# A change to a kernel

A Trainium2 kernel in raw Bass. Each change is traced through the code before it is run; then its result is given, and at the end why.

## The inputs

From the reference program:

~~~python
D_MODEL = 1024
BATCH = 1
SEQ = 256
DEPTH = 4
N_MIXERS = 3
HEAD_DIM = 64
N_HEADS = 12
MIX_WIDTH = N_HEADS * HEAD_DIM
N_MEM = 256
N_MEM_HEADS = 4
MEM_WIDTH = N_MEM_HEADS * HEAD_DIM
ROPE_DIM = HEAD_DIM // 4
ROPE_THETA = 500000.0
POS_OFFSET_RANGE = 8192
IDX_HEADS = 8
IDX_DIM = 64
TOPK_MAX = 256
QBLOCK_A = 64
DIL_PAIRS = ((128, 1), (512, 4), (2048, 16))
B_GROUP_HEADS = 4
B_V_DIM = MIX_WIDTH // B_GROUP_HEADS
MOBA_BLOCK = 256
MOBA_TOPK = 3
QBLOCK_C = 16
D_FF = -(-8 * D_MODEL // (3 * 256)) * 256
ALPHA = (2 * DEPTH) ** 0.25
BETA = (8 * DEPTH) ** -0.25
LN_EPS = 1e-5
WIDTH_A = 3 * MIX_WIDTH + IDX_HEADS * IDX_DIM + IDX_HEADS + IDX_DIM + MEM_WIDTH
WIDTH_BC = 3 * MIX_WIDTH + MEM_WIDTH
DEPTH_2 = 2
RW_HEADS = 8
RW_HEAD = 64
RW_DIM = RW_HEADS * RW_HEAD
RW_LORA_W = 64
RW_LORA_A = 64
RW_LORA_G = 128
RW_SPLITS = [RW_DIM, 2 * RW_DIM, 3 * RW_DIM, 3 * RW_DIM + RW_LORA_W,
             3 * RW_DIM + RW_LORA_W + RW_LORA_A]
SG_GROUPS = 4
SG_CHUNK = 128
def setup_inputs(seed=0):
    out = dict(first_inputs(seed))
    for name, value in second_inputs(seed + 1).items():
        if name != "x":
            out[name + "_2"] = value
    return out
def setup_inputs(seed=0):
    import zlib
    import numpy as np
    out = dict(_drawn_inputs(seed))
    spreads = {}
    factors = {'mem_ln_g': 8.0,
     'mem_ln_b': 5.239,
     'idx_kn_g': 6.04,
     'idx_kn_b': 8.0,
     'rw_w2_2': 8.0,
     'rw_a0_2': 2.786,
     'rw_k_k_2': 6.945,
     'rw_k_a_2': 4.851,
     'rw_gn_g_2': 8.0,
     'rw_gn_b_2': 8.0,
     'sg_ln_g_2': 8.0,
     'sg_ln_b_2': 8.0,
     'mla_q_norm_2': 8.0,
     'mla_kv_norm_2': 8.0,
     'moe_b_group_2': 8.0,
     'moe_b_expert_2': 8.0}
    for name, (base, spread) in spreads.items():
        noise = np.random.default_rng([zlib.crc32(name.encode()), seed]).standard_normal(out[name].shape)
        drawn = base * np.exp(spread * noise) if base else spread * noise
        out[name] = jnp.asarray(drawn.astype(out[name].dtype))
    for name, factor in factors.items():
        out[name] = (out[name] * factor).astype(out[name].dtype)
    return out
~~~

## The kernel

This version passes the check below. Parts that the changes do not touch are left out, as marked.

~~~python
import math
from contextlib import ExitStack, contextmanager
import numpy as np
import concourse.bass as bass
from concourse import mybir
ALU = mybir.AluOpType
ACT = mybir.ActivationFunctionType
AX = mybir.AxisListType
F32 = mybir.dt.float32
I32 = mybir.dt.int32
U32 = mybir.dt.uint32
P = 128
D = 1024
SEQ = 256
NT = SEQ // P
# ... lines 16 to 45 left out
GROUPS, PER_GROUP = 4, 8
EXPERTS = GROUPS * PER_GROUP
MOE_FF = 512
TOGETHER = 4
# ... lines 50 to 58 stand in the diff
SECOND_LAYERS = DEPTH_2
ROOTS = NT * (1 + 2 * FIRST_LAYERS + len(range(0, FIRST_LAYERS, 3)) + 3 * SECOND_LAYERS
              + 3 * len(range(0, SECOND_LAYERS, 2)) + len(range(1, SECOND_LAYERS, 2)))
# ... lines 62 to 69 left out
CONST_PARTS = [("ident", P), ("causal", NT * SEQ), ("dilated", 3 * NT * SEQ), ("inv_freq", ROPE_HALF),
               ("rw_masks", 4 * P), ("rw_levels", 6 * P), ("rw_chunk", 2), ("sg_mask", P),
               ("rope2_cos", NT * 16), ("rope2_sin", NT * 16), ("numbers", EXPERTS), ("places", PLACES), ("one", P),
# ... lines 73 to 85 left out
        at, n = CONST_AT[name]
# ... lines 87 to 113 left out
class Tally:
    def __init__(self, sem, ahead=0):
        self.sem = sem
        self.n = -ahead
        self.turn = None
    def skip(self, k=1):
        self.n += k
    def next(self, k=1):
        self.n += k
        return self.value()
# ... lines 124 to 126 left out
    def value(self):
        if self.turn is None:
            return self.n
        i, per = self.turn
# ... lines 131 to 133 left out
def rounds(eng, count, per):
    first = {t: t.n for t in per}
    with eng.Fori(0, count) as i:
        for t, k in per.items():
            t.turn = (i, k)
        yield i
        for t, k in per.items():
            assert t.n - first[t] == k, (t.sem, t.n - first[t], k)
            t.turn = None
            t.n = first[t] + k * count
def chunks_of(width):
    return [(c, min(512, width - c)) for c in range(0, width, 512)]
def build(nc, A, out):
    ctx = ExitStack()
    with ctx:
        def sem(name):
            return ctx.enter_context(nc.semaphore(name))
        def psum(name, banks):
            return ctx.enter_context(nc.psum_tensor(name, [P, banks, 512], F32))
        ring = ctx.enter_context(nc.sbuf_tensor("ring", [P, RING, SLOT], F32))
        x = ctx.enter_context(nc.sbuf_tensor("x", [P, NT, D], F32))
        ident = ctx.enter_context(nc.sbuf_tensor("ident", [P, P], F32))
        causal = ctx.enter_context(nc.sbuf_tensor("causal", [P, NT, SEQ], F32))
        small = ctx.enter_context(nc.sbuf_tensor("small", [P, 128], F32))
# ... lines 158 to 164 stand in the diff
            assert offset + n <= ARENA, (offset, dims)
            v = arena[:, offset:offset + n]
            if len(dims) == 1:
                return v
            names = "abcde"[:len(dims)]
            return v.rearrange(f"p ({' '.join(names)}) -> p {' '.join(names)}",
                               **dict(zip(names, dims)))
# ... lines 172 to 174 left out
        PROJ = 6144
        projA = at(PROJ, NT, WIDTH_A)
        projBC = at(PROJ, NT, WIDTH_BC)
        unit_gap = PROJ + NT * WIDTH_BC
# ... lines 179 to 193 left out
        idx_relu = at(ATT + 2048, 2, 2, SEQ)
        idx_score = at(ATT + 1024, NT, SEQ)
        ki2 = at(ATT, NT, 2, DH)
# ... lines 197 to 204 stand in the diff
        group_hot = at(GATE + 224, NT, GROUPS)
        group8 = at(GATE + 240, NT, 8)
        top8 = at(GATE + 256, NT, 8)
        router = at(GATE + 272, NT, 16)
        hot = at(GATE + 304, NT, EXPERTS)
        numbers = at(GATE + 368, EXPERTS)
        chosen = at(GATE + 400, NT, COLUMNS)
        place_of = at(GATE + 480, NT, COLUMNS)
        late_gates = at(GATE + 560, NT, EXPERTS)
        most = at(GATE + 624, 8)
        places = at(GATE + 640, PLACES)
        PAIR = GATE + 768
        rowsT = at(PAIR, KD, P)
        pair_silu = at(PAIR + 1024, MOE_FF)
        pair_h = at(PAIR + 1536, MOE_FF)
        pair_hT = at(PAIR + 2048, 4, P)
        spreadT = at(PAIR + 2560, NT, P)
        pair_y = at(PAIR + 2816, D)
        gathering = at(PAIR + 3840, NT, P)
# ... lines 224 to 229 stand in the diff
        rw_G = at(RW + 2048, RW_HEADS, 4 * P)
        shifted = [at(RW + 2048, NT, 256)] + [at(RW + 2560 + 1024 * n, NT, 512) for n in range(2)]
        shifted_values = [at(4096, 512), at(RW + 12288, 512)]
# ... lines 233 to 277 left out
        top_score = small[:, 88:96]
        angle = small[:, 96:112].rearrange("p (t f) -> p t f", t=NT)
        turns = small[:, 112:128].rearrange("p (t f) -> p t f", t=NT)
# ... lines 281 to 287 stand in the diff
        tr_full, tr_done = sem("tr_full"), sem("tr_done")
        ln_done = sem("ln_done")
        y_taken = sem("y_taken")
# ... lines 291 to 303 left out
        selected, selection_used = sem("selected"), sem("selection_used")
        x_ordered = sem("x_ordered")
        pair_out, combined, y_added = sem("pair_out"), sem("combined"), sem("y_added")
# ... lines 307 to 309 left out
        rest_silu = [sem(f"rest_silu{n}") for n in range(SECOND_LAYERS)]
        rest_hidden = [sem(f"rest_hidden{n}") for n in range(SECOND_LAYERS)]
# ... lines 312 to 321 left out
        units_gated, tile_ready = sem("units_gated"), sem("tile_ready")
        y_read = sem("y_read")
        dve_step = sem("dve_step")
# ... lines 325 to 330 stand in the diff
            return [(t, k) for t in range(NT) for k in range(NT) if k <= t or not causal_pair]
        def logit_columns(t, causal_pair):
            lo = t * (P if causal_pair else SEQ)
            return slice(lo, lo + (P * (t + 1) if causal_pair else SEQ))
        def turned_columns(k, causal_pair):
            return slice(k * SEQ, 384 if causal_pair and k else k * SEQ + SEQ)
# ... lines 337 to 340 left out
        def unit_columns(t, g=None):
            n = P * (t + 1)
            lo = 3 * P * t
            return slice(lo, lo + 3 * n) if g is None else slice(lo + n * g, lo + n * g + n)
# ... lines 345 to 348 left out
        def _(sp):
            free = Tally(slots_used, ahead=RING)
            place = [0]
            def slot():
                if free.due():
                    sp.wait_ge(slots_used, free.value())
                s = place[0] % RING
                place[0] += 1
                return s
            def load(s, lo, hi, src):
                dst = ring[:, s, lo:hi]
                if len(src.shape) == 3:
                    dst = dst.rearrange("p (k n) -> p k n", k=src.shape[1])
                sp.dma_start(dst, src).then_inc(slot_full[s], 16)
            def load_chunk(w, c, n, per=4):
                K = w.shape[0]
                per = min(per, K // P)
# ... lines 366 to 371 left out
            def load_units_out(w):
                def halves(s, u, c):
                    for e in range(2):
                        src = w[384 * u + 192 * e:384 * u + 192 * e + 192, c:c + 512].rearrange("(j r) n -> r j n", r=64)
                        place_at = UNIT_ORDER.index(3 * u) % 4
                        dst = ring[64 * e:64 * e + 64, s, 512 * place_at:512 * (place_at + 3)].rearrange("p (j n) -> p j n", j=3)
                        sp.dma_start(dst, src).then_inc(slot_full[s], 16)
# ... lines 379 to 402 left out
            def load_moe(layer):
                s = slot()
                v = ring[:, s, 0:KD * 36].rearrange("p (k n) -> p k n", k=KD)
                for lo, hi, name in ((0, GROUPS, "moe_w_group_2"), (GROUPS, 36, "moe_w_expert_2")):
                    sp.dma_start(v[:, :, lo:hi], A[name][layer].rearrange("(k p) n -> p k n", p=P)).then_inc(slot_full[s], 16)
                load(s, 512, 516, rows(A["moe_b_group_2"][layer]))
                load(s, 516, 548, rows(A["moe_b_expert_2"][layer]))
                lo, hi = CONST_AT[ROUTER_PARTS[0]][0], sum(CONST_AT[ROUTER_PARTS[-1]])
                load(s, ROUTER_CONST, ROUTER_CONST + hi - lo, A["consts"][:, lo:hi])
                def pieces(e, order):
                    for name in ("moe_w_gate_2", "moe_w_up_2"):
                        for k in range(2):
# ... lines 415 to 425 stand in the diff
                with sp.If(overflow):
                    sp.wait_ge(slots_used, place[0])
                    with rounds(sp, EXPERTS, {t_added: 1}) as i:
                        sp.wait_ge(rest_added[layer], t_added.next())
                        for n, src in enumerate(pieces(i, "(k p) n -> p k n")):
                            dst = ring[:, n, :].rearrange("p (k n) -> p k n", k=src.shape[1])
                            sp.dma_start(dst, src).then_inc(rest_loaded[layer], 16)
                    sp.wait_ge(rest_added[layer], t_added.next())
# ... lines 434 to 436 left out
            sp.dma_start(ident[:, :], const("ident")).then_inc(x_loaded, 16)
            sp.dma_start(x[:, :, :], A["x"][0].rearrange("(t p) d -> p t d", p=P)).then_inc(x_loaded, 16)
            sp.dma_start(memrows, A["mem"][0].rearrange("(t p) d -> p t d", p=P)).then_inc(input_loaded, 16)
            sp.dma_start(causal[:, :, :].rearrange("p t k -> p (t k)"), const("causal")).then_inc(input_loaded, 16)
            sp.dma_start(inv_freq, const("inv_freq")).then_inc(input_loaded, 16)
            sp.dma_start(ints[:, 0:NT].bitcast(I32), A["positions"]).then_inc(input_loaded, 16)
# ... lines 443 to 468 left out
            for layer in range(SECOND_LAYERS):
                j = layer // 2
                if layer % 2 == 0:
# ... lines 472 to 481 left out
                    sp.dma_start(ring[0:64, s, 0:512], A["rw_w2_2"][j]).then_inc(slot_full[s], 16)
                    sp.dma_start(ring[64:128, s, 0:512], A["rw_a2_2"][j]).then_inc(slot_full[s], 16)
# ... lines 484 to 528 left out
            sp.wait_ge(ln_done, NT * LAYER_NORMS)
            sp.dma_start(out[0].rearrange("(t p) d -> p t d", p=P), x[:, :, :]).then_inc(out_written, 16)
            sp.wait_ge(out_written, 16)
        @block.tensor
        def _(pe):
            full = [Tally(s) for s in slot_full]
            place = [0]
            t_proj = Tally(proj_done, ahead=2)
            t_tr = Tally(tr_done, ahead=2)
# ... lines 538 to 543 left out
            t_h = Tally(h_done)
            t_gu_free = Tally(h_done, ahead=2)
            t_y = Tally(y_added)
            t_taken = Tally(y_taken)
            t_selected, t_out = Tally(selected), Tally(pair_out)
            t_gm = Tally(gm_done, ahead=2)
            t_vec, t_act = Tally(vec_for_pe), Tally(act_for_pe)
            tr_items = [0]
            lin_items = [0]
            pairs_done = [0]
            def slot(loads=1):
                s = place[0] % RING
                place[0] += 1
                pe.wait_ge(slot_full[s], full[s].next(16 * loads))
                return s
# ... lines 559 to 563 left out
            def output_linear(srcT, free_slots=0, between=None, order=tuple(range(KD)), stored=None, placed=tuple(range(KD)), loads=1):
                w = []
                waited = set()
                for t in range(NT):
# ... lines 568 to 570 left out
                    for c in range(2):
                        for i, b in enumerate(order):
# ... lines 573 to 583 left out
                            if free_slots:
                                last.then_inc(slots_used, 1)
                                free_slots -= 1
                            if t == NT - 1 and i % 4 == 3:
                                last.then_inc(slots_used, 1)
# ... lines 589 to 592 left out
            def linear_by_tile(srcT, K, widths, between, told_apart=False):
# ... lines 594 to 609 left out
                for i, (pair, n, w) in enumerate(head):
                    for k in range(kt):
                        last = mm(lin[:, pair + 1, 0:n], srcT[:, k, P:2 * P], w[k // 4][:, k % 4, :], start=k == 0, stop=k == kt - 1)
                        if not told_apart:
                            if k % 4 == 3:
                                last.then_inc(slots_used, 1)
                        elif k == kt - 1:
                            last.then_inc(lin_full, 1)
                        elif i == 1 and k == 0:
                            last.then_inc(slots_used, kt // 4)
            def linear_chunk(srcT, K, n, after_each=None):
                kt = K // P
                per = min(4, kt)
# ... lines 623 to 626 left out
                for k0 in range(0, kt, per):
                    s = slot()
                    w = ring[:, s, 0:per * n].rearrange("p (k n) -> p k n", k=per)
                    for t in range(NT):
# ... lines 631 to 633 left out
                        if t == NT - 1:
                            last.then_inc(slots_used, 1)
# ... lines 636 to 640 left out
            def next_memory_kv(between):
# ... lines 642 to 654 left out
                last.then_inc(slots_used, 1)
            def transposes(pieces, free_slots=0):
                b = tr_items[0] % 2
                tr_items[0] += 1
                if t_tr.due():
                    pe.wait_ge(tr_done, t_tr.value())
                for j, src in enumerate(pieces):
# ... lines 662 to 664 left out
                    elif free_slots:
                        ins.then_inc(slots_used, 1)
# ... lines 667 to 677 left out
            def await_transposes():
                pe.wait_ge(tr_done, tr_items[0])
# ... lines 680 to 703 left out
            def attend_pairs(pairs, between=None, banks_free=None):
                base, count = pairs_done[0], len(pairs)
                pairs_done[0] += count
                def logits(i):
                    j = base + i
                    parts, _, causal_pair = pairs[i]
# ... lines 710 to 732 left out
                def values(i):
                    j = base + i
                    _, v, causal_pair = pairs[i]
# ... lines 736 to 801 left out
            def ffn():
                def gate_and_up(u):
                    gate, up = slot(), slot()
                    for f in range(2):
                        if t_gu_free.due():
                            pe.wait_ge(h_done, t_gu_free.value())
                        for s, lo in ((gate, 0), (up, SEQ)):
# ... lines 809 to 812 left out
                            if f == 1:
                                last.then_inc(slots_used, 1)
# ... lines 815 to 823 left out
                for u in range(FFN_UNITS):
# ... lines 825 to 828 left out
                    if u < FFN_UNITS - FFN_HELD:
                        w = down_rows()
                        for f in range(2):
                            pe.wait_ge(h_done, t_h.next())
                            for t in range(NT):
                                last = products(u, w, f, t)
                        last.then_inc(slots_used, 1)
                held = range(FFN_UNITS - FFN_HELD, FFN_UNITS)
                rows = {}
                for u in held:
                    rows[u] = down_rows()
                    for f in range(2):
                        pe.wait_ge(h_done, t_h.next())
                        last = products(u, rows[u], f, 0)
                last.then_inc(pe_for_vec, 1)
                for u in held:
# ... lines 845 to 848 left out
                    last.then_inc(slots_used, 1)
            def linear_columns(srcT, chunks, between=None, inside=None):
                for c in range(chunks):
# ... lines 852 to 858 left out
                    for blk in range(4):
# ... lines 860 to 865 left out
                        for k in range(KD):
                            last = mm(o, w[k // 4][:, k % 4, blk * P:(blk + 1) * P], srcT[:, k, :], start=k == 0, stop=k == KD - 1)
                            if blk == 3 and k % 4 == 3:
                                last.then_inc(slots_used, 1)
            def mixer_ab():
# ... lines 871 to 913 left out
                def decays(t, freed):
                    upto, strict = ring[:, const, P:2 * P], ring[:, const, 0:P]
                    ins = mm(lin[:, 3, :], upto, rw_rate[t])
                    if freed:
                        ins.then_inc(slots_used, freed)
# ... lines 919 to 922 left out
                pe.wait_ge(slot_full[const], full_const.n + 16)
# ... lines 924 to 933 left out
                for t in range(NT):
# ... lines 935 to 965 left out
                    for level in range(1, 6):
                        for g in range(2):
                            pe.wait_ge(vec_for_pe, t_vec.next(1 if level == 1 or g == 0 else 2))
                            for h in halves[g]:
                                last = mm(lin[:, g, h % 4 * P:(h % 4 + 1) * P], rw_BT[level % 2][:, h, :], rw_X[:, h, :])
                                if t + h == 0 and level == 2:
                                    last.then_inc(slots_used, 10)
# ... lines 973 to 1029 left out
            def mla():
# ... lines 1031 to 1036 left out
                def columns_of_heads(w, width, first, free_slots=0):
                    for c in range(2):
                        pair = pair_of_banks()
                        for blk in range(4):
                            o = lin[:, pair + blk // 2, blk % 2 * SEQ:(blk % 2 + 1) * SEQ]
                            for k in range(2):
                                for e in range(2):
                                    lo = (2 * (4 * c + blk) + e) * width
                                    last = mm(o[64 * e:64 * e + 64, :], w[k][:, lo:lo + 64], latentT[:, first + k, :], start=k == 0, stop=k == 1)
                                    if free_slots:
                                        last.then_inc(slots_used, free_slots)
# ... lines 1048 to 1085 left out
                first = attend_pairs(pairs)
                output_linear(mixT, stored={b: (pair_stored, first + 1 + b) for b in range(KD)})
            def memory_attention(layer):
# ... lines 1089 to 1102 left out
                first = t_pv.n + 4
# ... lines 1104 to 1113 left out
            def moe(layer):
# ... lines 1115 to 1128 left out
                mm(sco[:, 1, 0:COLUMNS], earlier, chosen[:, 0, :])
                mm(sco[:, 1, 64:64 + COLUMNS], every, chosen[:, 0, :], stop=False)
                mm(sco[:, 1, 64:64 + COLUMNS], earlier, chosen[:, 1, :], start=False)
                mm(sco[:, 1, 128:128 + COLUMNS], every, chosen[:, 0, :], stop=False)
                mm(sco[:, 1, 128:128 + COLUMNS], every, chosen[:, 1, :], start=False).then_inc(slots_used, 1)
                banks = [tr_items[0] % 2, 1 - tr_items[0] % 2]
# ... lines 1135 to 1140 stand in the diff
                        for k in range(4):
                            for t in range(NT):
                                last = mm(trp[:, banks[half], k * P:(k + 1) * P], moe_x[:, t, half, k, :], gathering[:, t, :],
                                          start=t == 0, stop=t == NT - 1)
                        last.then_inc(tr_full, 1)
                def combine(t):
                    for n in range(2):
                        last = mm(lin[:, 2 * (1 - t) + n, :], spreadT[:, t, :], pair_y[:, n * 512:(n + 1) * 512])
# ... lines 1149 to 1171 stand in the diff
                        for f in range(2):
# ... lines 1173 to 1186 stand in the diff
                                    last = mm(lin[r, n, :], pair_hT[:, 2 * half + f, r], wd[:, f, n * 512:(n + 1) * 512],
                                              start=half + f == 0, stop=half + f == 2)
                                    if f + n == 2:
                                        last.then_inc(slots_used, 1)
                                    elif half + f + n == 0 and r == expert_rows[0]:
# ... lines 1192 to 1206 stand in the diff
                with pe.If(overflow):
                    pe.wait_ge(y_added, t_y.value())
                    with rounds(pe, EXPERTS, {t_loaded: 96, t_hidden: 4, t_added: 1}):
                        pe.wait_ge(rest_loaded[layer], t_loaded.next(96))
                        for f in range(4):
                            for slots, lo in (((0, 1), 0), ((2, 3), SEQ)):
                                for k in range(KD):
                                    wk = ring[:, slots[k // 4], :].rearrange("p (k n) -> p k n", k=4)
# ... lines 1215 to 1217 left out
                            pe.wait_ge(rest_hidden[layer], t_hidden.next())
# ... lines 1219 to 1231 left out
            for layer in range(FIRST_LAYERS):
# ... lines 1233 to 1307 left out
                if kind == 1:
# ... lines 1309 to 1312 left out
                    first = attend_pairs(mem_pairs, lambda: unit_values(0, lin[:, 2:4, :], proj), lambda: pe.wait_ge(unit_stored, 1))
# ... lines 1314 to 1317 left out
                else:
                    first = attend_pairs(mem_pairs + pairs, last_chunk)
# ... lines 1320 to 1330 left out
            for layer in range(SECOND_LAYERS):
# ... lines 1332 to 1348 left out
                if layer + 1 < SECOND_LAYERS:
                    even_lin()
                    pe.wait_ge(y_added, t_y.n - 1)
# ... lines 1352 to 1358 left out
        def _(act):
            used = Tally(slots_used)
            t_tr, t_smax, t_pt, t_pv = Tally(tr_full), Tally(smax_done), Tally(pt_full), Tally(pv_full)
            t_dots, t_added = Tally(dots_full), Tally(score_added, ahead=2)
            t_gu, t_h = Tally(gu_full), Tally(h_done, ahead=2)
            t_vec, t_pe = Tally(vec_for_act), Tally(pe_for_act)
            t_lin = Tally(lin_full)
            tr_items = [0]
# ... lines 1367 to 1373 left out
            def evacuate_chunks(K, chunks, dst):
                for lo, n in chunks:
                    act.wait_ge(slots_used, used.next(max(1, K // 512)))
# ... lines 1377 to 1381 left out
            def evacuate_transposes(dst, rows=P, scale=1.0):
                b = tr_items[0] % 2
                tr_items[0] += 1
                act.wait_ge(tr_full, t_tr.next())
                shape = dst.shape
# ... lines 1387 to 1452 left out
            def ffn():
                for u in range(FFN_UNITS):
                    for f in range(2):
                        if f == 0:
                            act.wait_ge(gu_full, t_gu.next())
                        else:
                            act.wait_ge(slots_used, used.next(2))
                        if t_h.due():
                            act.wait_ge(h_done, t_h.value())
                        nc.scalar.activation(silu_g[:, f, :], sco[:, f, 0:SEQ], ACT.Silu).then_inc(silu_done, 1)
# ... lines 1463 to 1549 left out
            def evacuate_columns(dst, chunks, scale=1.0):
                for c in chunks:
                    act.wait_ge(slots_used, used.next(2))
# ... lines 1553 to 1557 left out
            def mla():
                def evacuate_full(dst, scale=1.0):
# ... lines 1560 to 1563 left out
                    src = lin[:, pair:pair + 2, :]
                    if dst.shape[1] == 4:
                        src = src.rearrange("p a (b c) -> p (a b) c", b=2)
                    nc.scalar.activation(dst, src, ACT.Copy, scale=scale).then_inc(proj_done, 1)
# ... lines 1568 to 1600 left out
            def moe(layer):
                used.skip(1)
# ... lines 1603 to 1611 left out
                banks = [tr_items[0] % 2, 1 - tr_items[0] % 2]
                def gathered():
                    for half in range(2):
                        act.wait_ge(tr_full, t_tr.next())
# ... lines 1616 to 1622 stand in the diff
                    act.wait_ge(tr_full, t_tr.next())
# ... lines 1624 to 1633 stand in the diff
                with act.If(overflow):
# ... lines 1635 to 1641 stand in the diff
                proj = projA if kind == 0 else projBC
                chunks = FIRST_CHUNKS[kind]
                even_lin()
                evacuate_chunks(D, chunks[:3], proj)
                if layer == 0:
                    used.skip(1)
# ... lines 1648 to 1724 left out
        def _(pool):
# ... lines 1726 to 1734 left out
        def _(dve):
            used = Tally(slots_used)
# ... lines 1737 to 1742 left out
            t_gu, t_silu, t_h = Tally(gu_full), Tally(silu_done), Tally(h_done)
            t_root = Tally(root_done)
            t_gm, t_gm_done = Tally(gm_full), Tally(gm_done)
            t_y = Tally(y_added)
            t_taken = Tally(y_taken)
            t_combined, t_selection = Tally(combined), Tally(selection_used)
# ... lines 1749 to 1751 left out
            ring_fill = [0] * RING
            place = [0]
            def passed(n, loads=1):
                for _ in range(n):
                    ring_fill[place[0] % RING] += 16 * loads
                    place[0] += 1
                used.skip(n)
            def own_slot(loads):
                s = place[0] % RING
                passed(1, loads)
                dve.wait_ge(slot_full[s], ring_fill[s])
# ... lines 1763 to 1789 left out
            def add_and_normalise(alpha):
                complete = used.n
                s = own_slot(2)
                for t in range(NT):
                    if t == 0:
                        dve.wait_ge(pe_for_vec, t_pe.next())
                    else:
                        dve.wait_ge(slots_used, complete)
# ... lines 1798 to 1832 left out
            def add_groups(u):
                dve.wait_ge(unit_exps, u + 1)
                first, second, third = [[unit_P[u][:, :, unit_columns(t, g)] for t in range(NT)] for g in range(3)]
# ... lines 1836 to 1931 left out
            def ffn():
                for u in range(FFN_UNITS):
                    for f in range(2):
                        dve.wait_ge(silu_done, t_silu.next())
                        V.tensor_tensor(hT[:, u % 4, f, :], silu_g[:, f, :], sco[:, f, SEQ:2 * SEQ], ALU.mult).then_inc(h_done, 1)
# ... lines 1937 to 1955 left out
            def mixer_ab():
# ... lines 1957 to 1993 left out
                def mixed(which):
                    lo, n = AB_MIXED[which]
                    ps, before = p_ab[:, :, lo:lo + n], shifted[which]
# ... lines 1997 to 2000 left out
                dve.wait_ge(slot_full[mu], mu_filled)
# ... lines 2002 to 2012 left out
                def mixed_values(t):
                    lo, n = AB_VALUES
                    ps, before = p_ab[:, t, lo:lo + n], shifted_values[t]
# ... lines 2016 to 2019 left out
                dve.wait_ge(slot_full[lora], lora_filled)
# ... lines 2021 to 2030 left out
                dve.wait_ge(slot_full[p0], p0_filled)
# ... lines 2032 to 2070 left out
                dve.wait_ge(slot_full[const], const_filled)
                dve.wait_ge(slot_full[gn], gn_filled)
# ... lines 2073 to 2161 left out
            def mla():
# ... lines 2163 to 2188 left out
                t_proj.skip(1)
                dve.wait_ge(proj_done, t_proj.next())
                passed(2 + 2)
# ... lines 2192 to 2196 left out
                ins.then_inc(vec_for_pe, 1)
                t_proj.skip(2 + 2 + 2)
                attend_pairs([causal] * (MLA_HEADS // 2), range(KD))
# ... lines 2200 to 2209 stand in the diff
                V.tensor_copy(logits36, sco[:, 0, 0:128].rearrange("p (t n) -> p t n", t=NT)[:, :, 0:36])
                V.memset(router, 0.0).then_inc(dve_step, 1)
                dve.wait_ge(dve_step, t_step.next())
# ... lines 2213 to 2264 left out
                e2, total, norm, first, second = [router[:, :, c:c + 1] for c in (11, 9, 12, 13, 14)]
# ... lines 2266 to 2282 left out
                for t in tiles:
                    V.tensor_tensor(gates[:, t, 0:EXPERTS], gates[:, t, 0:EXPERTS], hot[:, t, :], ALU.add)
                dve.wait_ge(slots_used, used.n)
                V.tensor_reduce(most[:, 0:1], sco[:, 1, 128:128 + EXPERTS], AX.X, ALU.max)
                for t in range(NT):
                    ins = V.tensor_copy(place_of[:, t, :], sco[:, 1, 64 * t:64 * t + COLUMNS])
# ... lines 2289 to 2292 left out
            def moe(layer):
                route()
                def select(first):
# ... lines 2296 to 2305 stand in the diff
                        dve.wait_ge(y_added, t_y.next())
                        V.tensor_tensor(moe_sum[:, t, :], moe_sum[:, t, :], lin[:, 2 * (1 - t):2 * (1 - t) + 2, :].rearrange("p a b -> p (a b)"),
                                        ALU.add).then_inc(y_added, 1)
                select(0)
# ... lines 2310 to 2325 stand in the diff
                t_rest_silu, t_output, t_added = Tally(rest_silu[layer]), Tally(rest_output[layer]), Tally(rest_added[layer])
                with dve.If(overflow):
                    for t in range(NT):
                        ins = V.scalar_tensor_tensor(late_gates[:, t, :], place_of[:, t, 0:EXPERTS], float(PLACES), gates[:, t, 0:EXPERTS], ALU.is_ge, ALU.mult)
                    ins.then_inc(rest_added[layer], 1)
# ... lines 2331 to 2337 stand in the diff
                            ins = V.scalar_tensor_tensor(moe_sum[:, t, :], lin[:, 2 * t:2 * t + 2, :].rearrange("p a b -> p (a b)"),
                                                         late_gates[:, t, bass.ds(i, 1)], moe_sum[:, t, :], ALU.mult, ALU.add)
                        ins.then_inc(rest_added[layer], 1)
                    dve.wait_ge(rest_added[layer], t_added.next())
                if layer + 1 < SECOND_LAYERS:
                    passed(2)
# ... lines 2344 to 2484 left out
~~~

## The check

Each version is built for the chip and then run in the instruction-level simulator with its race detector on. The run must end, and the outputs must be finite and agree with the reference within bounds. A version can fail by a data race, a semaphore race, a deadlock, NaN or inf, wrong values, a read of memory that it has not written, or a refusal by the build. The simulator fills memory that was never written with NaN and refuses most reads of bytes that still belong to an earlier tile.

## Change 1, to the kernel above

~~~diff
--- before.py
+++ after.py
@@ -50,9 +50,15 @@
 ROUNDS = EXPERTS // TOGETHER
 PIECES = 6 * TOGETHER
 PLACES = P // TOGETHER
-COLUMNS = EXPERTS + TOGETHER
+COLUMNS = EXPERTS
 RING = 12
 SLOT = 2048
+EXPERT_EXTRA = 6
+def expert_slots(first):
+    early = [(first + s) % RING for s in range(RING - 2)]
+    late = [(first + s) % RING for s in range(RING - 2, RING)]
+    cycle = early + [RING + s for s in range(EXPERT_EXTRA)] + late
+    return [cycle[m % len(cycle)] for m in range(ROUNDS * PIECES)]
 FFN_UNITS = D_FF // (2 * P)
 FFN_HELD = 3
 FIRST_LAYERS = DEPTH
@@ -158,7 +164,7 @@
         ints = ctx.enter_context(nc.sbuf_tensor("ints", [P, 16 + SECOND_LAYERS], U32))
         roots = ctx.enter_context(nc.sbuf_tensor("roots", [P, 5, 8], F32))
         ones = ctx.enter_context(nc.sbuf_tensor("ones", [P, DH], F32))
-        ARENA = 25056
+        ARENA = 25600
         arena = ctx.enter_context(nc.sbuf_tensor("arena", [P, ARENA], F32))
         def at(offset, *dims):
             n = math.prod(dims)
@@ -197,8 +203,7 @@
         rope_tmp = at(ATT + 3072, 4, 24 * ROPE_HALF)
         silu_g = at(PROJ, 2, SEQ)
         hT = at(PROJ + 512, 4, 2, SEQ)
-        rest_hT = at(PROJ + 512, 4, SEQ)
-        GATE = PROJ + 512 + 2048
+        GATE = PROJ
         gates = at(GATE, NT, COLUMNS)
         logits36 = at(GATE + 80, NT, GROUPS + EXPERTS)
         picked = at(GATE + 160, NT, GROUPS, PER_GROUP)
@@ -224,6 +229,10 @@
         gated = at(PAIR + 4096, NT, P)
         moe_sum = at(2048, NT, D)
         moe_x = at(PAIR + 4352, NT, 2, 4, P)
+        EXTRA = PAIR + 4352 + NT * D
+        extra = at(EXTRA, EXPERT_EXTRA, SLOT)
+        rest_silu_g = at(EXTRA, SEQ)
+        rest_hT = at(EXTRA + 512, 4, SEQ)
         p_ab = at(PROJ, NT, AB_IN)
         RW = PROJ + NT * AB_IN
         rwT = at(RW, 4, 4, P)
@@ -281,7 +290,7 @@
         lin = psum("lin", 4)
         trp = psum("trp", 2)
         sco = psum("sco", 2)
-        slot_full = [sem(f"slot_full{s}") for s in range(RING)]
+        slot_full = [sem(f"slot_full{s}") for s in range(RING + EXPERT_EXTRA)]
         slots_used = sem("slots_used")
         x_loaded, input_loaded = sem("x_loaded"), sem("input_loaded")
         proj_done = sem("proj_done")
@@ -325,6 +334,8 @@
         root_asked, root_done = sem("root_asked"), sem("root_done")
         pool_step = sem("pool_step")
         out_written = sem("out_written")
+        def slot_rows(s):
+            return ring[:, s, :] if s < RING else extra[:, s - RING, :]
         def kind_of(layer):
             return layer % 3
         def key_blocks(causal_pair):
@@ -415,11 +426,19 @@
                             yield A[name][layer, e, k * 512:(k + 1) * 512, :].rearrange(order, p=P)
                     for f in range(2):
                         yield A["moe_w_down_2"][layer, e, f * 256:(f + 1) * 256, :].rearrange(order, p=P)
-                with rounds(sp, ROUNDS, {free: PIECES}) as i:
-                    for same_part in zip(*[list(pieces(i * TOGETHER + n, "(p k) n -> p k n")) for n in range(TOGETHER)]):
-                        for src in same_part:
-                            load(slot(), 0, SLOT, src)
-                place[0] += (ROUNDS - 1) * PIECES
+                slots = expert_slots(place[0])
+                before = place[0]
+                for i in range(ROUNDS):
+                    same_parts = zip(*[pieces(i * TOGETHER + n, "(p k) n -> p k n") for n in range(TOGETHER)])
+                    for m, src in enumerate((src for part in same_parts for src in part), i * PIECES):
+                        s = slots[m]
+                        if m >= RING + EXPERT_EXTRA:
+                            sp.wait_ge(slots_used, before + m - RING - EXPERT_EXTRA + 1)
+                        elif s < RING:
+                            sp.wait_ge(slots_used, before + (s - before) % RING - RING + 1)
+                        sp.dma_start(slot_rows(s).rearrange("p (k n) -> p k n", k=src.shape[1]), src).then_inc(slot_full[s], 16)
+                free.skip(ROUNDS * PIECES)
+                place[0] += ROUNDS * PIECES
                 sp.wait_ge(overflow_known, layer + 1)
                 overflow = sp.value_load(ints[0:1, 16 + layer:17 + layer], min_val=0, max_val=1)
                 t_added = Tally(rest_added[layer])
@@ -1135,6 +1154,16 @@
                 t_columns = Tally(tr_done)
                 t_columns.skip(tr_items[0])
                 expert_rows = [slice(n * PLACES, (n + 1) * PLACES) for n in range(TOGETHER)]
+                slots = expert_slots(place[0])
+                place[0] += ROUNDS * PIECES
+                next_slot = iter(slots)
+                def expert_parts(k):
+                    parts = []
+                    for _ in range(TOGETHER):
+                        s = next(next_slot)
+                        pe.wait_ge(slot_full[s], full[s].next(16))
+                        parts.append(slot_rows(s).rearrange("p (k n) -> p k n", k=k))
+                    return parts
                 def gather():
                     pe.wait_ge(selected, t_selected.next())
                     for half in range(2):
@@ -1149,23 +1178,21 @@
                     last.then_inc(combined, 1)
                 pe.wait_ge(x_ordered, layer + 1)
                 gather()
-                per = {t_selected: 1, t_columns: 4, t_h: 1, t_y: 2, t_out: 1}
-                for s in range(RING):
-                    per[full[s]] = 16 * PIECES // RING
                 t_y.skip(NT)
-                with rounds(pe, ROUNDS, per):
+                for i in range(ROUNDS):
                     pe.wait_ge(tr_done, t_columns.next(2))
                     for gate_or_up in range(2):
                         for half in range(2):
-                            parts = [ring[:, slot(), :].rearrange("p (k n) -> p k n", k=4) for _ in range(TOGETHER)]
+                            parts = expert_parts(4)
                             for k in range(4):
                                 for r, wk in zip(expert_rows, parts):
                                     last = mm(sco[r, gate_or_up, :], rowsT[:, 4 * half + k, r], wk[:, k, :],
                                               start=half + k == 0, stop=half == 1 and k == 3)
                                     if k == 3:
                                         last.then_inc(slots_used, 1)
-                    pe.wait_ge(pair_out, t_out.next())
-                    combine(1)
+                    if i:
+                        pe.wait_ge(pair_out, t_out.next())
+                        combine(1)
                     pe.wait_ge(h_done, t_h.next())
                     for half in range(2):
                         every_second = pair_h[:, half * 256:(half + 1) * 256].rearrange("p (f k) -> p k f", k=2)
@@ -1173,14 +1200,18 @@
                             b = 2 * half + f
                             last = nc.tensor.transpose(trp[:, banks[0], b * P:(b + 1) * P], every_second[:, f, :], ident[:, :])
                     last.then_inc(tr_full, 1)
-                    combine(0)
+                    if i:
+                        combine(0)
+                    pe.wait_ge(selected, t_selected.next())
                     for t in range(NT):
                         last = nc.tensor.transpose(trp[:, banks[1], t * P:(t + 1) * P], gated[:, t, :], ident[:, :])
                     last.then_inc(tr_full, 1)
-                    pe.wait_ge(y_added, t_y.next())
+                    if i:
+                        pe.wait_ge(y_added, t_y.next())
+                        t_y.skip(1)
                     pe.wait_ge(tr_done, t_columns.next())
                     for half in range(2):
-                        parts = [ring[:, slot(), :].rearrange("p (k n) -> p k n", k=2) for _ in range(TOGETHER)]
+                        parts = expert_parts(2)
                         for f in range(2):
                             for n in range(2):
                                 for r, wd in zip(expert_rows, parts):
@@ -1192,15 +1223,15 @@
                                         last.then_inc(selection_used, 1)
                         if half == 0:
                             pe.wait_ge(tr_done, t_columns.next())
-                            gather()
-                    t_y.skip(1)
-                place[0] += (ROUNDS - 1) * PIECES
+                            if i + 1 < ROUNDS:
+                                gather()
                 pe.wait_ge(pair_out, t_out.next())
                 combine(1)
+                pe.wait_ge(y_added, t_y.n)
                 combine(0)
                 t_y.skip(NT)
-                tr_items[0] += 4 * ROUNDS + 2
-                t_tr.skip(4 * ROUNDS + 2)
+                tr_items[0] += 4 * ROUNDS
+                t_tr.skip(4 * ROUNDS)
                 pe.wait_ge(overflow_known, layer + 1)
                 overflow = pe.value_load(ints[0:1, 16 + layer:17 + layer], min_val=0, max_val=1)
                 t_loaded, t_hidden, t_added = Tally(rest_loaded[layer]), Tally(rest_hidden[layer]), Tally(rest_added[layer])
@@ -1616,7 +1647,7 @@
                         nc.scalar.activation(rowsT[:, 4 * half:4 * half + 4, :].rearrange("p a b -> p (a b)"), trp[:, banks[half], :],
                                              ACT.Copy).then_inc(tr_done, 1)
                 gathered()
-                with rounds(act, ROUNDS, {t_tr: 4, used: PIECES}):
+                for i in range(ROUNDS):
                     act.wait_ge(slots_used, used.next(2 * TOGETHER))
                     nc.scalar.activation(pair_silu, sco[:, 0, :], ACT.Silu).then_inc(silu_done, 1)
                     used.skip(2 * TOGETHER)
@@ -1624,10 +1655,11 @@
                     nc.scalar.activation(pair_hT.rearrange("p a b -> p (a b)"), trp[:, banks[0], :], ACT.Copy).then_inc(tr_done, 1)
                     act.wait_ge(tr_full, t_tr.next())
                     nc.scalar.activation(spreadT.rearrange("p a b -> p (a b)"), trp[:, banks[1], 0:NT * P], ACT.Copy).then_inc(tr_done, 1)
-                    gathered()
+                    if i + 1 < ROUNDS:
+                        gathered()
                     act.wait_ge(slots_used, used.next(2 * TOGETHER))
                     nc.scalar.activation(pair_y, lin[:, 0:2, :].rearrange("p a b -> p (a b)"), ACT.Copy).then_inc(pair_out, 1)
-                tr_items[0] += 4 * ROUNDS + 2
+                tr_items[0] += 4 * ROUNDS
                 act.wait_ge(overflow_known, layer + 1)
                 overflow = act.value_load(ints[0:1, 16 + layer:17 + layer], min_val=0, max_val=1)
                 t_gate_up = Tally(rest_gate_up[layer])
@@ -1635,7 +1667,7 @@
                     with rounds(act, EXPERTS, {t_gate_up: 4}):
                         for f in range(4):
                             act.wait_ge(rest_gate_up[layer], t_gate_up.next())
-                            nc.scalar.activation(silu_g[:, 0, :], sco[:, 0, 0:SEQ], ACT.Silu).then_inc(rest_silu[layer], 1)
+                            nc.scalar.activation(rest_silu_g, sco[:, 0, 0:SEQ], ACT.Silu).then_inc(rest_silu[layer], 1)
             columns(xT)
             for layer in range(FIRST_LAYERS):
                 kind = kind_of(layer)
@@ -2200,10 +2232,6 @@
             def route():
                 s = own_slot(5)
                 V.memset(group8, MASKED)
-                V.memset(chosen, 0.0)
-                V.memset(gates, 0.0)
-                V.memset(spreadT, 0.0)
-                V.memset(pair_y, 0.0).then_inc(pair_out, 1)
                 V.tensor_copy(numbers, ring[:, s, router_const("numbers")])
                 V.tensor_copy(places, ring[:, s, router_const("places")])
                 dve.wait_ge(pe_for_vec, t_pe.next())
@@ -2296,10 +2324,10 @@
                     for dst, weight in ((gathering, chosen), (gated, gates)):
                         for t in range(NT):
                             for j in range(TOGETHER):
-                                column = bass.ds(first + j, 1)
+                                column = slice(first + j, first + j + 1)
                                 ins = V.tensor_scalar(dst[:, t, PLACES * j:PLACES * j + PLACES], places, place_of[:, t, column],
                                                       weight[:, t, column], ALU.is_equal, ALU.mult)
-                    ins.then_inc(selected, 1)
+                        ins.then_inc(selected, 1)
                 def add_combined():
                     for t in (1, 0):
                         dve.wait_ge(combined, t_combined.next())
@@ -2310,16 +2338,21 @@
                 check_overflow(layer)
                 for t in (1, 0):
                     V.tensor_scalar(moe_sum[:, t, :], x[:, t, :], ALPHA_2, None, ALU.mult).then_inc(y_added, 1)
-                with rounds(dve, ROUNDS, {t_silu: 1, used: PIECES, t_combined: 2, t_y: 2, t_selection: 1}) as i:
+                for i in range(ROUNDS):
                     dve.wait_ge(silu_done, t_silu.next())
                     dve.wait_ge(slots_used, used.next(4 * TOGETHER))
                     V.tensor_tensor(pair_h, pair_silu, sco[:, 1, :], ALU.mult).then_inc(h_done, 1)
                     used.skip(2 * TOGETHER)
-                    add_combined()
-                    dve.wait_ge(selection_used, t_selection.next())
-                    select(i * TOGETHER + TOGETHER)
-                used.skip(-EXPERTS * 6)
-                passed(EXPERTS * 6)
+                    if i:
+                        add_combined()
+                    if i + 1 < ROUNDS:
+                        dve.wait_ge(selection_used, t_selection.next())
+                        select((i + 1) * TOGETHER)
+                t_selection.skip(1)
+                for s in expert_slots(place[0]):
+                    if s < RING:
+                        ring_fill[s] += 16
+                place[0] += ROUNDS * PIECES
                 add_combined()
                 dve.wait_ge(y_added, t_y.next(2))
                 overflow = dve.value_load(ints[0:1, 16 + layer:17 + layer], min_val=0, max_val=1)
@@ -2331,7 +2364,7 @@
                     with rounds(dve, EXPERTS, {t_rest_silu: 4, t_output: 1, t_added: 1}) as i:
                         for f in range(4):
                             dve.wait_ge(rest_silu[layer], t_rest_silu.next())
-                            V.tensor_tensor(rest_hT[:, f, :], silu_g[:, 0, :], sco[:, 0, SEQ:2 * SEQ], ALU.mult).then_inc(rest_hidden[layer], 1)
+                            V.tensor_tensor(rest_hT[:, f, :], rest_silu_g, sco[:, 0, SEQ:2 * SEQ], ALU.mult).then_inc(rest_hidden[layer], 1)
                         dve.wait_ge(rest_output[layer], t_output.next())
                         dve.wait_ge(rest_added[layer], t_added.next())
                         for t in range(NT):
~~~

### Trace

1. The hunks in order.
 - Constants: `COLUMNS` 36→32; `expert_slots` makes an 18-slot cycle.
 - `ARENA` 25056→25600.
 - `GATE` moves from 8704 to 6144, and `PAIR` moves with it; `rest_hT` moves.
 - New `EXTRA`, `extra`, `rest_silu_g`.
 - `slot_full` grows to 18; `slot_rows` is new.
 - SP: expert loads unrolled with explicit waits.
 - PE: `expert_parts`, round 0 without `combine`, a second `selected` wait, no gather in the last round, other `tr` and `y_added` counts.
 - ACT: unrolled, last `gathered` dropped.
 - DVE: four memsets and one `pair_out` increment dropped, two `selected` increments per select, ring bookkeeping replaced, rest path renamed.

2. Space. `PAIR` = 6144+768 = 6912, `moe_x` = 11264..13311, `EXTRA` = 13312, plus 6×2048 = 25600. That equals `ARENA`, so the assert in `at` holds. SBUF bytes per partition: ring 98304, x 8192, ident 512, causal 2048, small 512, ints 72, roots 160, ones 256, arena 102400. The sum is 212456. The Trainium skill's SBUF page gives about 208 KiB usable, 212992 bytes. It fits with a few hundred bytes left, and rounding `ints` to 96 does not change that. All tensors printed in that block are counted.

3. Layout overlaps within the MoE. `late_gates` ends at GATE+624, `most` at +632, `places` starts at +640 and holds 32, ending below +768. `gates` needs 64 of 80 and `chosen` 64 of 80. `gated` ends at PAIR+4352 = 11264, where `moe_x` starts. `moe_sum` is 2048..4095. None of these overlaps.

4. Slot cycle. Positions 0..9 are ring offsets 0..9, positions 10..15 are extra 12..17, positions 16,17 are ring offsets 10,11. First trip: m=0 waits `before-11`, m=9 waits `before-2`, m=16 waits `before-1`, m=17 waits `before`. A slot at offset q last held item `before+q-12`, whose release is count `before+q-11`. Each wait matches, the router slot (offset 11) included. From m=18 the wait is `before+m-17`, the release of item m-18 in the same slot. Middle trip m=100: position 10, extra 12, waits `before+83`, item 82, also position 10. Correct.

5. Does SP's ordinary slot order hold afterwards? 192 = 10·18+12, so m=180..189 use ring offsets 0..9, m=190,191 use extra 0,1, and ring offsets 10,11 were last used at m=178,179. `place` grows by 192, a multiple of 12. The next item q waits `before+181+q`; offset q was last released at `before+181+q` for q≤9, and at 179 or 180 for offsets 10,11, earlier than 191 and 192. Closed. Releases on PE come in m order: four at `k == 3`, four at `f + n == 2`. The TensorE page states that matmuls complete in program order.

6. `slot_full` bookkeeping. PE does `full[s].next(16)` for each m over 18 tallies. DVE adds 16 to `ring_fill[s]` only for `s < RING` and never reads an extra slot. Both derive the order from `place[0]` before adding 192. Before reloading a slot SP waits for its release, and PE had waited for its full count, so two expert loads never share a semaphore in flight.

7. Who owns 13312..25599 when the extra slots at positions 10..15 load with no wait of their own? SP issues them after m=9's `slots_used >= before-2`. Item before-1 is the router slot. `add_and_normalise` takes `complete = used.n` and then one slot, which makes before-2 the norm slot; hence the wait covers the preceding output linear's weights. Its last matmul reads the attention result, so the arena producers feeding it are finished. Norm traffic printed uses `x` and `lin`; `moe_x` ends below `EXTRA`. Whether anything lives long above 15872 is in left-out lines; no printed line shows it. `shifted_values` and `rw_G` there belong to the mixer. This stays open as a risk only.

8. `GATE` at 6144: DVE writes `group8` first in `route`, after its own norm work, which waits for `slots_used` at `complete`. Readers of the old projection have therefore finished. `silu_g` and `hT` there now serve only the first layers' ffn.

9. Removed memsets. `spreadT` and `pair_y` were zeroed for the empty combine of round 0; that combine is now under `if i`. The first reads come in round 1, after ACT wrote both in round 0. The 4 padding columns of `gates` and `chosen` served the last select, which now ends at column 31. Do columns 0..31 get written without the memset? The full-width add `gates[:, t, 0:EXPERTS]` needs an earlier write; the lines between are left out, as is the write of `chosen`. Nothing printed shows a dependence on the zeros.

10. `pair_out`: ACT increments 8 times; PE waits in rounds 1..7 and once after, 8. `combined`: 7·2+2 = 16 on both sides. `y_added` on the layer's base: DVE's initial two give 2; adds give 3..18. DVE's waits inside `add_combined` are 1,2 up to 15,16, then `next(2)` = 18. PE skips to 2, waits 3 in round 1 and 15 in round 7, ending at 16. The final `pe.wait_ge(y_added, t_y.n)` is 16, the t=0 add of the previous combine, which frees lin banks 2,3 before `combine(0)`. That wait needs only round 7's adds, so it is no cycle. Then `skip(NT)` gives 18, and the later `t_y.n - 1` = 17 is the t=1 add, banks 0,1.

11. Within the loop, `combine(0)` in round i follows the `h_done` wait. DVE issues h of round i after the previous adds on its FIFO queue, and those adds finish earlier. Round 0's down matmuls into lin 0,1 have no `y_added` wait; the last reader there was the norm, and PE has waited on `selected`, later on DVE. No PSUM conflict.

12. `selected`: DVE increments after `gathering` and after `gated`, 8 selects, 16. PE: initial gather 1, round 0 gated 2, next gather 3, last gated 16. `selection_used` fires once per round at `half + f + n == 0` for the first rows, behind the gather and the gated transposes, so both buffers are free to rewrite. DVE waits 7 and skips 1: 8. Cycle question: PE's next gather needs select(i+1), which needs `selection_used` from half 0, already issued; DVE's preceding `add_combined` needs combines issued even earlier. No deadlock.

13. `tr_full`/`tr_done`: 2 initial, 2 per round for 8 rounds, 2 per round for 7: 32 = `4 * ROUNDS`. PE waits 2+1+1 per round, 32. Bank parity is kept. The next gather writes both banks only after the `pair_hT` and `spreadT` copies. `rowsT` is rewritten after the gate/up matmuls. ACT writes `pair_y` after down-release counts that follow both combines.

14. `used`: ACT 8+8+8 = 24 per round, DVE 16+8 = 24, total 192 each, matching `place`. Together with the old loop's 192, the old `used.skip(-EXPERTS * 6)` and `passed` also netted 192.

15. Shapes: sources come as part, then expert, and PE takes four experts per half in the same order. Gate pieces k=4,n=512 and down pieces k=2,n=1024 both fill 2048. The DVE selects use Python slices now, `[P,1]`, same dtype. Rest path: `rest_silu_g` and `rest_hT` lie in extra slot 12, last read by PE at m=190, before PE's rest matmuls that trigger ACT; and SP fills `ring`, not `extra`, there.

16. Weighing. Every counter, slot reuse and bank handover closes. The riskiest new access is the unguarded first DMA into `extra`; m=9's wait at `before-2` closes it for the output linear. The residual risks are left-out users of the upper arena, the left-out writes of `gates` and `chosen`, and the margin of a few hundred bytes. The forecast is that the version passes.

Verdict before the run: it passes the check (chance of passing: 80 in 100).

### Result

The version passed the check.

## Why change 1 passed

A near version failed with a data race:

~~~text
PsumBankConflict: PSUM bank conflict (core 0): PE WRITE(lin) and the earlier DVE READ(lin) both use PSUM bank 2, partitions 0-31, and nothing orders them: the earlier instruction is DVE instruction #1184 and engine PE is only synchronized with DVE instructions through #1183.
Prior Instruction I-13878 : DVE TensorTensor wait:S[y_added]>=14 out=[dt.float32@arena_set+2048:[[25600, 128], [1, 1024]]] in=[dt.float32@arena_set+2048:[[25600, 128], [1, 1024]], dt.float32@lin_set+1024:[[2048, 128], [1, 1024]]] op=AluOpType.add  update:S[y_added]++1
[cut]
~~~

From that version to this one:

~~~diff
--- before.py
+++ after.py
@@ -1228,4 +1228,5 @@
                 pe.wait_ge(pair_out, t_out.next())
                 combine(1)
+                pe.wait_ge(y_added, t_y.n)
                 combine(0)
                 t_y.skip(NT)
~~~

The easiest place to break is the last `combine(0)`, which overwrites `lin` banks 2 and 3. Within the rounds that write comes after the `h_done` wait, and DVE computes that `h` after the previous round's adds. After round 7 there is no next `h`. The new `if i + 1 < ROUNDS` guards also drop the last `gather()` and `select`; in the kernel before the change, that gather's `selected` wait came after the last in-loop `add_combined()`.

PE's `t_y` is 2 before the loop. Round 7 waits for 15, the t=1 add, then skips to 16. `pe.wait_ge(y_added, t_y.n)` therefore waits for 16, the increment of round 7's t=0 add.

The near version lacks only this line. Its message names a DVE add with `wait:S[y_added]>=14` reading `lin_set+1024`, bank 2. In the first MoE layer, DVE's round 7 waits are 13 and 14, so this is the t=0 add. PE was ordered only through #1183, likely the t=1 add, and the flagged instruction is #1184.

The rule is from the message: the PE write to a bank must be ordered after the DVE read. The PSUM page says two engines on one bank and quadrant at once raise an error on the chip. A `pair_out` wait on ACT does not provide that order. The chip itself was not run.

The trace in hindsight. The forecast was right. Step 10 decided it: it gives 16 as "the t=0 add of the previous combine, which frees lin banks 2,3 before `combine(0)`", and step 11 covers the earlier rounds. Step 7 is false in one place: "`shifted_values` and `rw_G` there" puts both in the upper arena, yet the first `shifted_values` is `at(4096, 512)`, columns 4096 to 4607; the placement of the rest depends on `AB_IN`, which is not printed. Step 7 on other users of the upper arena and on slot order, and step 9 on the writes of `gates` and `chosen`, rested on left-out lines. The pass settles for the simulator those doubts and, in its build, whether the SBUF margin suffices.

To carry over. When a loop's last trip loses a gather or select, list the waits that went with it, and check that the epilogue's write to each PSUM bank still waits for the last trip's reader of that same bank.
